# A change to a kernel

A Trainium2 kernel in raw Bass. Each change is traced through the code before it is run; then its result is given, and at the end why.

## The inputs

From the reference program:

~~~python
D_MODEL = 1024
BATCH = 1
SEQ = 256
DEPTH = 2
DEC_BATCH = 8
DEC_SEQ = 1
PAST_LEN = 2048
PAGE_SIZE = 128
D_CONV = D_MODEL // 2
CONV_W = 3
RET_HEADS = 4
RET_DK = 128
RET_DV = 128
D_RET = RET_HEADS * RET_DK
RET_CHUNK = 128
ROPE_BASE = 10000.0
D_FF = 3584
N_EXPERTS = 8
TOP_K = 2
D_EXPERT = 3584
D_PLE = 256
EPS = 1e-6
N_IN = 3 * D_CONV + 4 * D_RET + 2 * D_MODEL
N_DENSE = (DEPTH + 1) // 2
N_MOE = DEPTH // 2
kernel_name = "hybrid_conv_retention_moe_decoder_step"
_drawn_inputs = setup_inputs
def setup_inputs(seed: int = 0) -> dict:
    key = jax.random.key(seed)
    ks = jax.random.split(key, 32)
    f32 = jnp.float32
    nrm = lambda k, shape, scale: jax.random.normal(k, shape, f32) * scale
    gain = lambda k, shape: 1.0 + 0.02 * jax.random.normal(k, shape, f32)
    return {
        "x_prompt": nrm(ks[0], (BATCH, SEQ, D_MODEL), 1.0),
        "x_sample": nrm(ks[1], (DEC_BATCH, DEC_SEQ, D_MODEL), 1.0),
        "state_conv": nrm(ks[2], (DEPTH, DEC_BATCH, CONV_W - 1, D_CONV), 1.0),
        "state_ret": nrm(ks[3], (DEPTH, DEC_BATCH, RET_HEADS, RET_DK, RET_DV), 0.1),
        "p_prompt": nrm(ks[4], (DEPTH, BATCH, SEQ, D_PLE), 1.0),
        "p_sample": nrm(ks[5], (DEPTH, DEC_BATCH, DEC_SEQ, D_PLE), 1.0),
        "norm_mix_g": gain(ks[6], (DEPTH, D_MODEL)),
        "w_in": nrm(ks[7], (DEPTH, D_MODEL, N_IN), D_MODEL ** -0.5),
        "conv_w": nrm(ks[8], (DEPTH, CONV_W, D_CONV), CONV_W ** -0.5),
        "w_conv_out": nrm(ks[9], (DEPTH, D_CONV, D_MODEL), D_CONV ** -0.5),
        "w_ret_out": nrm(ks[10], (DEPTH, RET_HEADS * RET_DV, D_MODEL), (RET_HEADS * RET_DV) ** -0.5),
        "w_o": nrm(ks[11], (DEPTH, D_MODEL, D_MODEL), D_MODEL ** -0.5),
        "norm_ffn_g": gain(ks[12], (DEPTH, D_MODEL)),
        "w_dense_gu": nrm(ks[13], (N_DENSE, D_MODEL, 2 * D_FF), D_MODEL ** -0.5),
        "w_dense_down": nrm(ks[14], (N_DENSE, D_FF, D_MODEL), D_FF ** -0.5),
        "w_router": nrm(ks[15], (N_MOE, D_MODEL, N_EXPERTS), D_MODEL ** -0.5),
        "w_exp_gu": nrm(ks[16], (N_MOE, N_EXPERTS, D_MODEL, 2 * D_EXPERT), D_MODEL ** -0.5),
        "w_exp_down": nrm(ks[17], (N_MOE, N_EXPERTS, D_EXPERT, D_MODEL), D_EXPERT ** -0.5),
        "norm_ple_g": gain(ks[18], (DEPTH, D_MODEL)),
        "w_ple": nrm(ks[19], (DEPTH, D_PLE, D_MODEL), D_PLE ** -0.5),
        "w_ple_gate": nrm(ks[20], (DEPTH, D_MODEL, D_MODEL), D_MODEL ** -0.5),
        "norm_final_g": gain(ks[21], (D_MODEL,)),
    }
def setup_inputs(seed=0):
    import zlib
    import numpy as np
    out = dict(_drawn_inputs(seed))
    spreads = {}
    factors = {'norm_ple_g': 5.186, 'norm_final_g': 2.73}
    for name, (base, spread) in spreads.items():
        noise = np.random.default_rng([zlib.crc32(name.encode()), seed]).standard_normal(out[name].shape)
        drawn = base * np.exp(spread * noise) if base else spread * noise
        out[name] = __import__('jax').numpy.asarray(drawn.astype(out[name].dtype))
    for name, factor in factors.items():
        out[name] = (out[name] * factor).astype(out[name].dtype)
    return out
~~~

## The kernel

This version passes the check below. Parts that the changes do not touch are left out, as marked.

~~~python
import numpy as np
import concourse.bass as bass
from concourse import mybir
from contextlib import ExitStack
D = 1024
SEQ = 256
NB = 8
T = SEQ + NB
KT = D // 128
DC = 512
NH = 4
DK = 128
DR = NH * DK
DFF = 3584
NE = 8
# ... lines 16 to 19 left out
TT = 88
# ... lines 21 to 24 left out
C_ID, C_ONE, C_CENT = 0, 128, 256
C_COS, C_SIN = 384, 384 + T
C_DEC = C_SIN + T
C_KD = C_DEC + NH * SEQ
C_EYE24 = C_KD + NH * 2
C_M1, C_M2 = C_EYE24 + 8, C_EYE24 + 9
# ... lines 31 to 37 stand in the diff
    c[:, C_ID:C_ID + 128] = np.eye(128)
    c[:, C_ONE:C_ONE + 128] = 1.0
    c[:, C_CENT:C_CENT + 128] = np.eye(128) - 1.0 / DK
    half = DK // 2
    inv = (10000.0 ** (-np.arange(half) / half)).astype(np.float32)
    pos = np.concatenate([np.arange(SEQ), np.full(NB, PAST)]).astype(np.float32)
    ang = (pos[None, :] * inv[:, None]).astype(np.float32).astype(np.float64)
    c[:half, C_COS:C_COS + T] = np.cos(ang)
    c[half:, C_COS:C_COS + T] = np.cos(ang)
    c[:half, C_SIN:C_SIN + T] = np.sin(ang)
    c[half:, C_SIN:C_SIN + T] = -np.sin(ang)
    m = np.arange(128)[:, None]
    l = np.arange(SEQ)[None, :]
    s = DK ** -0.5
    for h in range(NH):
        lg = float(np.log(np.float32(GAMMA[h])))
        d = np.where(l >= m, np.exp(np.maximum(l - m, 0) * lg), 0.0) * s
        c[:, C_DEC + h * SEQ:C_DEC + (h + 1) * SEQ] = d
        for i in range(2):
            c[:, C_KD + 2 * h + i] = np.exp((SEQ - 1 - 128 * i - m[:, 0]) * lg) * s
    c[:24, C_EYE24:C_EYE24 + 8] = np.tile(np.eye(8), (3, 1))
    c[8:16, C_M1] = 1.0
    c[16:24, C_M2] = s
# ... lines 61 to 66 stand in the diff
    b, at = [], 0
    for l in range(DEPTH):
        s = {}
# ... lines 70 to 81 left out
ITEMS = 3 * NE
def tile_bases():
    b, at = [], 10
    for l in range(DEPTH):
        s = {}
        rows = [("in", 28), ("conv", 8), ("gate", 16), ("ret", 8), ("pw", 8), ("o", 8)]
        if l == 0:
            rows += [("gu0", 28), ("down0", 8), ("gu1", 28), ("down1", 8)]
        for name, n in rows + [("pg", 8)]:
# ... lines 91 to 96 left out
GAIN = {0: 0, 3: 8, 1: 16, 4: 24, 2: 32, 5: 40, 6: 48}
CONVW = 56
def program(nc, A, O):
    F32, F32R, I32, U32 = mybir.dt.float32, mybir.dt.float32r, mybir.dt.int32, mybir.dt.uint32
    ALU, ACT = mybir.AluOpType, mybir.ActivationFunctionType
    ds = bass.ds
    es = ExitStack()
    with es:
        def sb(name, shape, dt=F32):
            return es.enter_context(nc.sbuf_tensor(name, shape, dt))
        def sem(name):
            return es.enter_context(nc.semaphore(name))
        raw = sb("raw", [128, RAW, CH])
        whi = sb("whi", [128, CAST, CH], F32R)
        wlo = sb("wlo", [128, CAST, CH], F32R)
        x = sb("x", [128, KT, T])
        xh = sb("xh", [128, KT * T], F32R)
        xl = sb("xl", [128, KT * T], F32R)
        con = sb("con", [128, NCONST])
        idr = sb("idr", [128, 128], F32R)
        vec = sb("vec", [128, 80])
        cst = sb("cst", [128, DEPTH, 4, 16])
        ph = sb("ph", [128, 4, T], F32R)
        pl = sb("pl", [128, 4, T], F32R)
        ub = sb("ub", [128, 4, 2 + SEQ])
        us = sb("us", [128, 4, NB])
        cbt = sb("cbt", [128, 4, 18])
        rstd = sb("rstd", [128, T])
        sq = sb("sq", [128, T])
        sacc = sb("sacc", [128, T])
        FR = 28 * T
        fr_at = nc.sbuf_usable_end - FR * 4
        fr_at -= fr_at % 32
        fr = nc.alloc_sbuf_tensor_at("fr", [128, FR], F32R, offset=fr_at)
        scr = nc.alloc_sbuf_tensor_at("scr", [128, 20 * T], F32, offset=fr_at + 8 * T * 4)
        pg_ = nc.alloc_sbuf_tensor_at("pg_", [128, 8 * T], F32, offset=fr_at)
        z_at = fr_at - FR * 4
        z_at -= z_at % 32
        z = nc.alloc_sbuf_tensor_at("z", [128, FR], F32, offset=z_at)
        p2 = nc.alloc_sbuf_tensor_at("p2", [128, 16 * T], F32R, offset=z_at)
        PS = es.enter_context(nc.psum_tensor("PS", [128, 8, 512], F32))
        ident = con[:, C_ID:C_ID + 128]
        ones = con[:, C_ONE:C_ONE + 128]
        centre = con[:, C_CENT:C_CENT + 128]
        cos = con[:, C_COS:C_COS + T]
        sin = con[:, C_SIN:C_SIN + T]
        dec = con[:, C_DEC:C_DEC + NH * SEQ].rearrange("p (h l) -> p h l", h=NH)
        kd = con[:, C_KD:C_KD + 8]
        eye24 = con[0:24, C_EYE24:C_EYE24 + 8]
        m1, m2 = con[0:24, C_M1:C_M1 + 1], con[0:24, C_M2:C_M2 + 1]
        iota = con[0:TT, C_IOTA:C_IOTA + 128]
# ... lines 148 to 153 stand in the diff
        xlt = xl[:, :].rearrange("p (t c) -> p t c", c=T)
        p2t = p2[:, :].rearrange("p (t c) -> p t c", c=T)
        ph2t, pl2t = p2t[:, 0:8, :], p2t[:, 8:16, :]
# ... lines 157 to 159 left out
        xtok = z[0:TT, 0:3 * D].rearrange("p (t f) -> p t f", t=3)
# ... lines 161 to 176 left out
        gdiag = scr[:, 0:1024].rearrange("p (k c) -> p k c", k=KT)
        frs = sb("frs", [TT, 3, 3])
        FIN_BANK = ((3, 4), (5, 6), (7, 0))
        LAST_BANK = (5, 6, 2, 3, 4, 5, 6, 2)
# ... lines 181 to 184 left out
        gstat = scr[0:TT, 5184:5208].rearrange("p (a n) -> p a n", a=2)
        htok_h = fr[0:TT, 0:3072].rearrange("p (t f) -> p t f", t=3)
        htok_l = fr[0:TT, 3072:6144].rearrange("p (t f) -> p t f", t=3)
# ... lines 188 to 194 stand in the diff
        selT = pl[:, 0, :]
        sgm, aam = z[:, 0:512], z[:, 512:1024]
        wrr = sb("wrr", [128, 64])
        rt = z[0:TT, 1600:2200]
        wr2 = sb("wr2", [128, 128], F32R)
# ... lines 200 to 202 left out
        posm = sb("posm", [TT, 3, ITEMS + 1])
        rg = sb("rg", [TT, 3, 2 + ITEMS])
# ... lines 205 to 211 stand in the diff
        in_vec, in_crow, in_p, p_ready, p_lo = (sem("in_vec"), sem("in_crow"), sem("in_p"),
                                                sem("p_ready"), sem("p_lo"))
# ... lines 214 to 217 left out
        pool_chain, dve_chain = sem("pool_chain"), sem("dve_chain")
# ... lines 219 to 242 left out
        logit_ready, route_act, route_dve, rank_ready, routed = (
            sem("logit_ready"), sem("route_act"), sem("route_dve"), sem("rank_ready"), sem("routed"))
# ... lines 245 to 250 stand in the diff
            sem("table_ready"), sem("slot_rs"), sem("slot_gate"), sem("selT_ready"), sem("selT_done"))
# ... lines 252 to 258 stand in the diff
        sq2_ready, lgT_ready, lgT_done, count_ready = (sem("sq2_ready"), sem("lgT_ready"),
                                                       sem("lgT_done"), sem("count_ready"))
        sq_root = sb("sq_root", [128, T])
        nwt = sb("nwt", [128, T])
        epsb = sb("epsb", [128, 1])
        sgate = sb("sgate", [128, 1])
# ... lines 265 to 268 left out
        def x_at(norm, j):
            if norm == 5:
                return moe_done, j + 1
# ... lines 272 to 280 left out
        assert nc.sbuf_base <= z_at, (nc.sbuf_base, z_at)
        block = es.enter_context(nc.Block())
        def ple_loads(sp, load, rows, l, turns):
            b = CB[l]
            for i in range(4):
                load(b["pg"] + i, rows(A["w_ple_gate"][l], 8)[:, :, 256 * i:256 * i + 256], turns)
# ... lines 287 to 320 left out
        def _(sp):
# ... lines 322 to 327 left out
            sp.dma_start(con[:, 0:256], A["constants"][:, 0:256]).then_inc(in_id, 16)
# ... lines 329 to 333 left out
            def rows(w, nk):
                return w.rearrange("(k p) n -> p k n", p=128)[:, 0:nk, :]
            for l in range(DEPTH):
                b = CB[l]
                win = rows(A["w_in"][l], 8)
                if l == 0:
                    for i in range(14):
# ... lines 341 to 344 left out
                        if i == 4:
                            sp.dma_start(con[:, 256:], A["constants"][:, 256:]).then_inc(in_con, 16)
# ... lines 347 to 401 left out
        def _(pool):
            n_chain = [0]
            def link(ins):
                n_chain[0] += 1
                ins.then_inc(pool_chain, 1)
                pool.wait_ge(pool_chain, n_chain[0])
            def squares(norm):
                tiles = {0: 5, 5: 5, 6: 6}.get(norm, KT)
# ... lines 410 to 433 left out
            for l in range(DEPTH):
# ... lines 435 to 463 left out
                pool.nop().then_inc(cbt_ready, 1)
# ... lines 465 to 488 left out
                for j in range(KT):
                    pool.wait_ge(tile_taken, t["ret"] + j + 1)
                    pool.tensor_tensor(zt[:, j, :], zt[:, j, :], zt[:, 16 + j, :], ALU.add).then_inc(m32, 1)
# ... lines 492 to 495 left out
            pool.wait_ge(tokh_done, 6)
            pool.wait_ge(tokl_done, 6)
# ... lines 498 to 515 stand in the diff
            pool.wait_ge(out_right, 2)
            pool.dma_start(O["y_prompt"][0, TT:2 * TT, :], xtok[:, 1, :]).then_inc(out_mid, 16)
            pool.wait_ge(out_mid, 16)
# ... lines 519 to 522 left out
        def dense_act(act, cast, root, split_x):
# ... lines 524 to 530 left out
            def hi(q, pos, turns=0):
                act.wait_ge(f_act, 1 + q + 3 * turns)
                dst = frt[:, ds(turns * 6 + 2 * pos, 2), :]
                nc.scalar.activation(dst, ffn_tiles(q)[2], ACT.Copy).then_inc(f_hi, 1)
# ... lines 535 to 555 left out
        def ple_act(act, cast, root, split_x, l, turns=0):
# ... lines 557 to 562 left out
            for i in range(4):
# ... lines 564 to 569 left out
                if last and i == 1:
                    for k in range(KT):
                        nc.scalar.activation(gdiag[:, k, :], ident, ACT.Copy,
                                             scale=vec[:, GAIN[6] + k:GAIN[6] + k + 1]).then_inc(gdiag_done, 1)
# ... lines 574 to 579 left out
        def after(eng, sem_, n):
            if not (isinstance(n, int) and n <= 0):
                eng.wait_ge(sem_, n)
        def moe_act(act, cast, root, split_x):
            b = CB[1]["ffn"]
            act.wait_ge(in_wr, 16)
            nc.scalar.activation(wrh[:, :], wrr[:, :], ACT.Copy).then_inc(wr_hi, 1)
            act.wait_ge(logit_ready, 1)
            nc.scalar.activation(rt[:, 0:3], PS[0:TT, 7, 24:27], ACT.Sqrt, bias=epsb[0:TT, :],
                                 scale=1.0 / D).then_inc(route_act, 1)
            def token(i):
                act.wait_ge(tok_ready, 2 * i + 1)
                nc.scalar.activation(htok_h[:, i // 2, 512 * (i % 2):512 * (i % 2) + 512],
                                     PS[0:TT, 3 + i % 2, :], ACT.Copy).then_inc(tokh_done, 1)
# ... lines 594 to 597 left out
            def gathered():
                act.wait_ge(gath_ready, 1)
                nc.scalar.activation(gx[:, 0:512], PS[:, 5, :], ACT.Copy).then_inc(gx_left, 1)
            def turned(it):
                for i in range(2):
                    act.wait_ge(gT_ready, it * 2 + i + 1)
                    nc.scalar.activation(gh[:, 512 * i:512 * i + 512], PS[:, 5 + i, :], ACT.Copy).then_inc(gh_done, 1)
            def gate(m):
                act.wait_ge(g_ready, m + 1)
                nc.scalar.activation(sgm, PS[:, 2, :], ACT.Silu, scale=srs[:, 0:1]).then_inc(sg_done, 1)
            def hi(m):
                act.wait_ge(aT_ready, m + 1)
                nc.scalar.activation(actT_h, PS[:, 4, :], ACT.Copy).then_inc(aTh_done, 1)
            def hi_half(m, i):
                act.wait_ge(aT_ready, m + 1)
                cols = slice(256 * i, 256 * i + 256)
# ... lines 614 to 622 stand in the diff
                        outputs(back)
                    if s == 4 and fetch is not None:
                        turned(fetch)
                    if s == 5 and tail:
                        hi_half(m, 0)
                    cast(b + 4 + s + AHEAD, g)
                    if s == 1:
                        after(act, aa_done, m)
                        gate(m)
                        hi(m - 1)
# ... lines 633 to 639 left out
            def item(it, back, fetch):
                group(it * 7, it * 7 + 1, back=back)
                with act.Fori(0, 4) as j:
                    group(it * 7 + 1 + j, it * 7 + 2 + j)
                group(it * 7 + 5, it * 7 + 6, fetch=fetch, tail=fetch is None)
            act.wait_ge(routed, 1)
            n = act.value_load(passes[0:1, 0:1], min_val=1, max_val=3)
            most = act.value_load(passes[0:1, 1:2], min_val=NE - 2, max_val=ITEMS - 2)
            last = most + 1
# ... lines 649 to 657 left out
            with act.Fori(0, most) as before:
                item(before + 1, before, before + 2)
                boundary(before + 1)
            item(last, most, None)
# ... lines 662 to 665 left out
            for i in range(2):
                act.wait_ge(*((y_ready, last + 1) if i else (y_left, 1)))
                nc.scalar.activation(yh[:, 512 * i:512 * i + 512], PS[:, i, :], ACT.Copy,
                                     scale=sgate[:, 0:1]).then_inc(yh_done, 1)
# ... lines 670 to 676 left out
        def _(act):
            def cast(c, turns=0):
# ... lines 679 to 681 left out
                nc.scalar.activation(whi[:, c % CAST, :], raw[:, c % RAW, :], ACT.Copy).then_inc(hi_done, 1)
            def split_x(norm, tiles=range(KT)):
                for j in tiles:
                    act.wait_ge(*x_at(norm, j))
                    nc.scalar.activation((ph2t if norm == 2 else xht)[:, j, :], x[:, j, :], ACT.Copy,
                                         scale=vec[:, GAIN[norm] + j:GAIN[norm] + j + 1]).then_inc(xh_ready, 1)
            def root(norm):
# ... lines 689 to 692 left out
                nc.scalar.activation(sq_root[:, :], PS[:, 3, 0:T], ACT.Sqrt, bias=epsb[:, :],
                                     scale=1.0 / D).then_inc(root_ready, 1)
# ... lines 695 to 701 left out
            nc.scalar.activation(idr[:, :], ident, ACT.Copy).then_inc(idr_done, 1)
# ... lines 703 to 708 left out
            for l in range(DEPTH):
# ... lines 710 to 713 left out
                for i in range(1, 14):
                    cast(b["in"] + i + AHEAD)
                    if l == 0 and i == 5:
                        act.wait_ge(p_ready, 1)
                        nc.scalar.activation(ph[:, :, :], PS[:, 4:8, 0:T], ACT.Copy).then_inc(p_hi, 1)
                act.wait_ge(a32, l + 1)
                nc.scalar.activation(fr[:, 0:4 * T], CHt, ACT.Copy).then_inc(a_hi, 1)
# ... lines 721 to 724 left out
                nc.scalar.activation(cout, PS[0:18, 7, 0:512], ACT.Copy).then_inc(cout_ready, 1)
# ... lines 726 to 730 left out
                for s in range(SLOTS):
                    if s < NH:
                        h = s
                        act.wait_ge(bank3_ready, 6 * l + s + 1)
                        for i in range(2):
                            nc.scalar.activation(ktok[:, 128 * i:128 * i + 128], PS[:, 3, 128 * i:128 * i + 128], ACT.Copy,
                                                 scale=kd[:, 2 * h + i:2 * h + i + 1]).then_inc(ktok_ready, 1)
                        nc.scalar.activation(kst, PS[0:24, 3, 256:384], ACT.Copy, scale=m1).then_inc(ktok_ready, 1)
                        nc.scalar.activation(kraw, PS[0:24, 3, 256:384], ACT.Copy).then_inc(kraw_ready, 1)
                    if 2 <= s < NH + 2:
                        act.wait_ge(bank3_ready, 6 * l + s + 1)
                        nc.scalar.activation(Qt[:, s - 2, SEQ:T], PS[:, 3, 384:384 + NB], ACT.Copy).then_inc(os_taken, 1)
                    if 1 <= s < NH + 1:
                        act.wait_ge(o_ready, 4 * l + s)
                        nc.scalar.activation(so[:, s - 1, :], PS[:, 5, 384:512], ACT.Copy).then_inc(so_ready, 1)
                        nc.scalar.activation(Qt[:, s - 1, 0:SEQ], PS[:, 5, 0:SEQ], ACT.Copy).then_inc(o_taken, 1)
                    if s == 6:
                        act.wait_ge(cent_ready, l + 1)
                        nc.scalar.activation(Qt, PS[:, 4:8, 0:T], ACT.Copy).then_inc(oc_ready, 1)
                    if s == 7:
                        act.wait_ge(var_ready, l + 1)
                        nc.scalar.activation(gstat[:, 0, :], PS[0:TT, 3, 0:12], ACT.Sqrt, bias=epsb[0:TT, :],
                                             scale=1.0 / DK).then_inc(groot_ready, 1)
# ... lines 754 to 756 left out
                    if s < 2:
                        for j in range(4 * s, 4 * s + 4):
                            p = t["conv"] + j
                            act.wait_ge(tile_ready, p + 1)
                            nc.scalar.activation(zt[:, j, :], PS[:, p % RING, 0:T], ACT.Copy).then_inc(tile_taken, 1)
# ... lines 762 to 765 left out
                    if s == 8:
                        act.wait_ge(r32, l + 1)
                        nc.scalar.activation(fr[:, 0:4 * T], Qt, ACT.Copy).then_inc(r_hi, 1)
# ... lines 769 to 773 left out
                def m_round(j):
                    act.wait_ge(m32, 8 * l + j + 1)
                    nc.scalar.activation(frt[:, 8 + j, :], zt[:, j, :], ACT.Copy).then_inc(m_hi, 1)
                def take_pw(j):
                    p = t["pw"] + j
                    act.wait_ge(tile_ready, p + 1)
                    nc.scalar.activation(zt[:, 20 + j, :], PS[:, p % RING, 0:T], ACT.Copy).then_inc(tile_taken, 1)
# ... lines 781 to 802 left out
            nc.scalar.activation(frs[:, 0, :], PS[0:TT, 1, 0:3], ACT.Sqrt, bias=epsb[0:TT, :],
                                 scale=1.0 / D).then_inc(root_ready, 1)
            act.wait_ge(frs_ready, 1)
            for i in range(3):
                act.wait_ge(finT_ready, 1)
                nc.scalar.activation(xtok[:, i, 0:512], PS[0:TT, FIN_BANK[i][0], :], ACT.Copy,
                                     scale=frs[:, 1, i:i + 1]).then_inc(out_left, 1)
# ... lines 810 to 812 left out
        def dense_dve(dve, v, cast, recip, take, split_x):
# ... lines 814 to 839 left out
            for hf in range(2):
# ... lines 841 to 847 left out
                for i in range(8):
# ... lines 849 to 853 left out
                    v.tensor_tensor(x[:, i, :], PS[:, p % RING, 0:T], x[:, i, :], ALU.add).then_inc(tile_taken, 1)
                    dve.wait_ge(tile_taken, p + 1)
            split_x(16, 2, 7)
        def ple_dve(dve, v, cast, recip, take, split_x, l, turns=0):
            b, t = CB[l], TB[l]
            last = l == DEPTH - 1
            def add(j):
# ... lines 861 to 864 left out
                v.tensor_tensor(x[:, j, :], x[:, j, :], pg_tile(l, j), ALU.add).then_inc(x_ready, 1)
# ... lines 866 to 888 left out
        def moe_dve(dve, v, cast, recip, take, split_x, link, n_chain, newton, more_squares):
# ... lines 890 to 917 left out
            for i in range(3):
                v.max_index(idx[:, i, :], top[:, i, :], lg[:, i, :]).then_inc(dve_chain, 1)
# ... lines 920 to 930 left out
            for i in range(2):
                ins = v.tensor_tensor(eq[:, i], iota8.unsqueeze(1).to_broadcast([TT, 3, 8]),
                                      idf[:, :, i:i + 1].to_broadcast([TT, 3, 8]), ALU.is_equal)
# ... lines 934 to 936 left out
            v.tensor_tensor(mask, eq[:, 0], eq[:, 1], ALU.add).then_inc(route_dve, 1)
# ... lines 938 to 941 left out
            link(v.tensor_scalar(posm[:, :, 0:NE], PS[0:TT, 7, 32:56].rearrange("p (t e) -> p t e", t=3),
                                 10000.0, None, ALU.add))
            link(v.tensor_tensor(posm[:, :, 0:NE], posm[:, :, 0:NE], mask, ALU.mult))
            link(v.tensor_scalar(posm[:, :, 0:NE], posm[:, :, 0:NE], -10000.0, None, ALU.add))
            def select(it):
                for i in range(3):
                    v.tensor_scalar(sel[:, i, :], iota, posm[:, i, it if isinstance(it, slice) else ds(it, 1)],
                                    None, ALU.is_equal).then_inc(sel_ready, 1)
            select(slice(0, 1))
            dve.wait_ge(route_act, 2)
            link(v.tensor_tensor(den, ex[:, :, 0], ex[:, :, 1], ALU.add))
            link(v.reciprocal(rden, den))
            link(v.tensor_tensor(gt, ex, rden.unsqueeze(2).to_broadcast([TT, 3, 2]), ALU.mult))
            for i in range(2):
                link(v.tensor_tensor(gm[:, i], eq[:, i], gt[:, :, i:i + 1].to_broadcast([TT, 3, 8]), ALU.mult))
            for ps in range(3):
                v.tensor_tensor(rg[:, :, 2 + NE * ps:2 + NE * ps + NE], gm[:, 0], gm[:, 1], ALU.add).then_inc(dve_chain, 1)
            n_chain[0] += 3
            dve.wait_ge(count_ready, 1)
            link(v.max(cnt[:, 0:8], PS[0:1, 0, 0:8]))
            link(v.tensor_scalar(cnt[:, 8:9], cnt[:, 0:1], 128.5, 1.0, ALU.is_gt, ALU.add))
            link(v.scalar_tensor_tensor(cnt[:, 9:10], cnt[:, 0:1], 256.5, cnt[:, 8:9], ALU.is_gt, ALU.add))
            v.tensor_scalar(passes[:, 1:2], cnt[:, 9:10], float(NE), -2.0, ALU.mult, ALU.add).then_inc(dve_chain, 1)
            v.tensor_copy(passes[:, 0:1], cnt[:, 9:10]).then_inc(dve_chain, 1)
            for ps in range(1, 3):
                v.tensor_scalar(posm[:, :, NE * ps:NE * ps + NE], posm[:, :, 0:NE], -128.0 * ps, None,
                                ALU.add).then_inc(dve_chain, 1)
            v.tensor_scalar(posm[:, :, ITEMS:ITEMS + 1], posm[:, :, 0:1], -384.0, None, ALU.add).then_inc(dve_chain, 1)
            n_chain[0] += 5
            dve.wait_ge(dve_chain, n_chain[0])
            dve.nop().then_inc(routed, 1)
# ... lines 973 to 975 left out
            def turned(it):
                for i in range(2):
# ... lines 978 to 993 stand in the diff
                v.scalar_tensor_tensor(aam, PS[:, 3, :], srs[:, 0:1], sgm, ALU.mult, ALU.mult).then_inc(aa_done, 1)
            def lo(m):
                dve.wait_ge(aTh_done, m + 1)
                v.tensor_tensor(actT_l, PS[:, 4, :], actT_h.bitcast(F32), ALU.subtract).then_inc(aTl_done, 1)
            def rescale(it):
                dve.wait_ge(table_ready, it + 1)
# ... lines 1000 to 1022 stand in the diff
                        lo_half(m, 0)
                    if s == 2:
                        lo(m - 1)
                    if s == 4 and fetch is not None:
                        turned(fetch)
                    cast(b + 4 + s + AHEAD, g)
                    if s == 4 and not tail:
                        product(m)
# ... lines 1031 to 1048 stand in the diff
                        lo(it * 7 + 6)
                    cast(b + 4 + s + AHEAD, it * 7 + 6)
                    if s == 4:
                        dve.wait_ge(slot_rs, it + 2)
# ... lines 1053 to 1060 stand in the diff
            dve.wait_ge(routed, 1)
            n = dve.value_load(passes[0:1, 0:1], min_val=1, max_val=3)
            most = dve.value_load(passes[0:1, 1:2], min_val=NE - 2, max_val=ITEMS - 2)
            last = most + 1
# ... lines 1065 to 1070 stand in the diff
            product(0)
            item(0, None, 1)
            boundary(0)
            with dve.Fori(0, most) as before:
                item(before + 1, before, before + 2)
                boundary(before + 1)
            item(last, most, None)
# ... lines 1078 to 1086 stand in the diff
            split_x(40, 5, 7)
            dve.wait_ge(moe_done, KT)
            more_squares()
            ple_dve(dve, v, cast, recip, take, split_x, 1, n * (NE * MOE_TURNS))
        @block.vector
        def _(dve):
            v = nc.vector
            n_chain = [0]
            def link(ins):
                n_chain[0] += 1
                ins.then_inc(dve_chain, 1)
                dve.wait_ge(dve_chain, n_chain[0])
# ... lines 1099 to 1107 left out
            def newton(y, ms, last=None):
                link(v.tensor_tensor(ms, ms, y, ALU.mult))
                link(v.scalar_tensor_tensor(ms, ms, -0.5, y, ALU.mult, ALU.mult))
                if last is None:
                    link(v.scalar_tensor_tensor(y, ms, 1.5, y, ALU.add, ALU.mult))
                else:
                    v.scalar_tensor_tensor(y, ms, 1.5, y, ALU.add, ALU.mult).then_inc(last, 1)
            def more_squares():
                v.tensor_tensor(nwt[:, :], x[:, 5, :], x[:, 5, :], ALU.mult).then_inc(dve_chain, 1)
                n_chain[0] += 1
                for j in (6, 7):
                    link(v.tensor_tensor(sq_root[:, :], x[:, j, :], x[:, j, :], ALU.mult))
                    ins = v.tensor_tensor(nwt[:, :], nwt[:, :], sq_root[:, :], ALU.add)
                    if j == 6:
                        link(ins)
                ins.then_inc(sq2_ready, 1)
            def recip(norm):
                k = turn_of(norm)
                dve.wait_ge(root_ready, k + 1)
                v.tensor_scalar(nwt[:, :], PS[:, 3, 0:T], 1.0 / D, EPS, ALU.mult, ALU.add).then_inc(ms_ready, 1)
                link(v.reciprocal(rstd[:, :], sq_root[:, :]))
# ... lines 1129 to 1154 left out
            for l in range(DEPTH):
# ... lines 1156 to 1166 left out
                def rope(X, half, n):
# ... lines 1168 to 1173 left out
                    else:
                        link(v.tensor_tensor(X, X, cos.unsqueeze(1).to_broadcast([128, 4, T]), ALU.mult))
                        v.tensor_tensor(X, X, rtmp, ALU.add).then_inc(rope_ready, 1)
                        dve.wait_ge(rope_ready, n)
                old = cst[:, l, :, :].rearrange("p k (b w) -> p k b w", w=2)
                def conv(tap):
                    for j in range(4):
                        w = vec[:, CONVW + 12 * l + 4 * tap + j:CONVW + 12 * l + 4 * tap + j + 1]
                        yp, ys = CCt[:, j, 0:SEQ], CCt[:, j, SEQ:T]
# ... lines 1183 to 1185 left out
                        else:
                            v.scalar_tensor_tensor(yp, ub[:, j, tap:tap + SEQ], w, yp, ALU.mult, ALU.add).then_inc(dve_chain, 1)
# ... lines 1188 to 1191 left out
                for i in range(14):
                    w_in(i)
                    if i in (6, 7, 8):
# ... lines 1195 to 1197 left out
                        if i == 8:
                            dve.nop().then_inc(y_conv, 1)
# ... lines 1200 to 1212 left out
                for s in range(SLOTS):
                    if 1 <= s < NH + 1:
                        r = 4 * l + s - 1
                        def state(hf):
                            dve.wait_ge(kv_outer, 2 * r + hf + 1)
                            S = St[r % 2][:, 512 * hf:512 * hf + 512]
                            v.scalar_tensor_tensor(S, S, float(np.float32(GAMMA[s - 1])), PS[:, 7, :],
                                                   ALU.mult, ALU.add).then_inc(s_new, 1)
# ... lines 1221 to 1288 left out
                for i in range(4):
# ... lines 1290 to 1292 left out
                    for j in (2 * i, 2 * i + 1):
                        p = t["o"] + j
                        dve.wait_ge(tile_ready, p + 1)
                        v.tensor_tensor(x[:, j, :], PS[:, p % RING, 0:T], x[:, j, :], ALU.add).then_inc(tile_taken, 1)
# ... lines 1297 to 1327 left out
        def moe_pe(pe, ready, three, chunk, stat):
# ... lines 1329 to 1356 left out
            for i in range(6):
                for (src, bank, done) in ((xht, 3 + i % 2, tokh_done), (xlt, 5 + i % 2, tokl_done)):
                    if i > 1:
                        pe.wait_ge(done, i - 1)
# ... lines 1361 to 1374 left out
            def turn_operands(it):
                for h, done in enumerate((gx_left, gx_right)):
                    if isinstance(it, int) and it == 0:
                        pe.wait_ge(done, 1)
# ... lines 1379 to 1384 left out
            def up(c, s, bank, turns, done=None):
# ... lines 1386 to 1395 left out
                if s == 1:
                    ins.then_inc(done, 1)
            def down_chunk(c, turns, s, first, last, halves=False):
# ... lines 1399 to 1402 left out
                for n, (k, h) in enumerate(order):
# ... lines 1404 to 1408 left out
                    ins = mm(PS[:, h, :], ah, wh, start=first and kk == 0, stop=False)
# ... lines 1410 to 1417 left out
            def down(c, turns, first, last):
                for s in range(2):
                    down_chunk(c, turns, s, first, last)
            def turn(m):
                pe.wait_ge(aa_done, m + 1)
# ... lines 1423 to 1437 stand in the diff
                ins.then_inc(table_ready, 1)
            def turn_sel(it):
                pe.wait_ge(slot_gate, it + 1)
                for i in range(3):
# ... lines 1442 to 1448 stand in the diff
                    pe.wait_ge(gl_done, fetch * 2 + 2)
                after(pe, sg_done, m)
                up(c, 0, 2, g)
# ... lines 1452 to 1473 stand in the diff
                    down_chunk(c + 4, g, 0, False, False)
                    turn(m)
                    down_chunk(c + 4, g, 1, False, False)
                else:
# ... lines 1478 to 1485 stand in the diff
            def boundary(it):
                group(it * 7 + 6, it * 7 + 7, fetch=it + 1, new=True, last=True)
# ... lines 1488 to 1494 left out
            most = pe.value_load(passes[0:1, 1:2], min_val=NE - 2, max_val=ITEMS - 2)
            last = most + 1
# ... lines 1497 to 1505 left out
            with pe.Fori(0, most) as before:
                item(before + 1, before, before + 2)
                boundary(before + 1)
            item(last, most, None)
# ... lines 1510 to 1519 stand in the diff
            for k in range(KT):
                pe.wait_ge(xl_ready, 40 + k + 1)
# ... lines 1522 to 1527 left out
            for i in range(1, 4):
                c = CB[1]["pg"] + i
                ready(c, turns)
                for h in range(2):
# ... lines 1532 to 1534 left out
                    for k in range(KT):
# ... lines 1536 to 1543 left out
        def _(pe):
# ... lines 1545 to 1551 left out
            def three(out, wh, wl, ah, al, first, last, begins=False):
                ins = mm(out, wh, ah, start=first, stop=False)
# ... lines 1554 to 1557 left out
            def chunk(c, p, nk, nt, ah, al, turns=0, turns12=0, each=None, norm=None):
                ready(c, turns)
                W = nt * 128
                for n in range(nt):
                    out = free(p + n, turns12)
                    for k in range(nk):
                        if each is not None and n == 0:
# ... lines 1565 to 1646 left out
            nc.tensor.transpose(PS[:, 0, 0:56], vrow, con[0:56, C_ID:C_ID + 56]).then_inc(tile_ready, 1)
# ... lines 1648 to 1785 left out
            pe.wait_ge(gdiag_done, KT)
# ... lines 1787 to 1823 left out
~~~

## The check

Each version is built for the chip and then run in the instruction-level simulator with its race detector on. The run must end, and the outputs must be finite and agree with the reference within bounds. A version can fail by a data race, a semaphore race, a deadlock, NaN or inf, wrong values, a read of memory that it has not written, or a refusal by the build. The simulator fills memory that was never written with NaN and refuses most reads of bytes that still belong to an earlier tile.

## Change 1, to the kernel above

~~~diff
--- before.py
+++ after.py
@@ -31,7 +31,8 @@
 C_IOTA = C_EYE24 + 10
 C_TRI = C_IOTA + 128
 C_ROW = C_TRI + TT
-NCONST = C_ROW + 3
+C_SLOT = C_ROW + 3
+NCONST = C_SLOT + 1
 GAMMA = [1.0 - 2.0 ** (-5.0 - h) for h in range(NH)]
 def constants():
     c = np.zeros((128, NCONST), np.float32)
@@ -61,6 +62,7 @@
     c[:, C_IOTA:C_IOTA + 128] = np.arange(128)[None, :]
     t = np.arange(TT)
     c[:TT, C_TRI:C_TRI + TT] = (t[:, None] < t[None, :])
+    c[:, C_SLOT] = 3 * TT + 1 + np.arange(128)
     c[:TT, C_ROW:C_ROW + 3] = t[:, None] + TT * np.arange(3)[None, :] + 1
     return c
 def chunk_bases():
@@ -148,6 +150,7 @@
         iota8 = con[0:TT, C_IOTA:C_IOTA + 8]
         tri = con[0:TT, C_TRI:C_TRI + TT]
         row1 = con[0:TT, C_ROW:C_ROW + 3]
+        slot1 = con[:, C_SLOT:C_SLOT + 1]
         zt = z[:, :].rearrange("p (t c) -> p t c", c=T)
         frt = fr[:, :].rearrange("p (t c) -> p t c", c=T)
         xht = xh[:, :].rearrange("p (t c) -> p t c", c=T)
@@ -188,7 +191,10 @@
         actT_h, actT_l = fr[:, 6144:6656], fr[:, 6656:7168]
         gx = z[:, 3072:3072 + D]
         hsum = scr[0:TT, 960:960 + 3 * D].rearrange("p (t f) -> p t f", t=3)
+        NROW = 3 * TT + 128
         hrow = nc.dram_tensor("normed_rows", (3 * TT, D), F32, kind="Internal").ap()
+        yrow = nc.dram_tensor("expert_rows", (NROW, D), F32, kind="Internal").ap()
+        ys = z[:, 4096:4096 + D]
         gh, gl = xh[:, 0:D], xl[:, 0:D]
         yh, yl = xh[:, D:2 * D], xl[:, D:2 * D]
         sel = ph[0:TT, 0:2, :].rearrange("p a t -> p (a t)")[:, 0:384].rearrange("p (i s) -> p i s", i=3)
@@ -205,7 +211,9 @@
         srs = sb("srs", [128, 1])
         passes = sb("passes", [1, 2], I32)
         gidx = sb("gidx", [128, 1], U32)
-        idx = sb("idx", [TT, 3, 8], U32)
+        sidx = sb("sidx", [128, 1], U32)
+        gone = sb("gone", [128, 1])
+        idx = nc.alloc_sbuf_tensor_at("idx", [TT, 3, 8], U32, offset=z_at + 1904 * 4)
         raw_landed = [sem(f"raw_landed{i}") for i in range(RAW)]
         hi_done, lo_done, chunk_begun = sem("hi_done"), sem("lo_done"), sem("chunk_begun")
         in_con, in_id, in_x, in_wr = sem("in_con"), sem("in_id"), sem("in_x"), sem("in_wr")
@@ -245,6 +253,9 @@
         sel_ready, gath_ready, gx_left, gx_right = (sem("sel_ready"), sem("gath_ready"), sem("gx_left"),
                                                     sem("gx_right"))
         gT_ready, gh_done, gl_done = sem("gT_ready"), sem("gh_done"), sem("gl_done")
+        zero_done, yrow_out, sidx_done, ys_done, ys_go, ys_sent = (sem("zero_done"), sem("yrow_out"), sem("sidx_done"),
+                                                                   sem("ys_done"), sem("ys_go"), sem("ys_sent"))
+        acc_in, accT_ready, acc_added = sem("acc_in"), sem("accT_ready"), sem("acc_added")
         hsum_done, hrow_out, gidx_done, gx_go, gx_in = (sem("hsum_done"), sem("hrow_out"), sem("gidx_done"),
                                                         sem("gx_go"), sem("gx_in"))
         table_ready, slot_rs, slot_gate, selT_ready, selT_done = (
@@ -252,7 +263,7 @@
         g_ready, u_rdy, sg_done, aa_done = (sem("g_ready"), sem("u_rdy"), sem("sg_done"), sem("aa_done"))
         aT_ready, aTh_done, aTl_done = sem("aT_ready"), sem("aTh_done"), sem("aTl_done")
         y_ready, yh_done, yl_done = sem("y_ready"), sem("yh_done"), sem("yl_done")
-        scat_ready, scat_taken, moe_done = sem("scat_ready"), sem("scat_taken"), sem("moe_done")
+        scat_ready, moe_done = sem("scat_ready"), sem("moe_done")
         gdiag_done, finT_ready, frs_ready, out_left, out_right, out_sent = (
             sem("gdiag_done"), sem("finT_ready"), sem("frs_ready"), sem("out_left"),
             sem("out_right"), sem("out_sent"))
@@ -498,18 +509,37 @@
             pool.wait_ge(gath_ready, 2)
             pool.tensor_tensor(hsum, htok_h.bitcast(F32), htok_l.bitcast(F32), ALU.add).then_inc(hsum_done, 1)
             pool.wait_ge(hsum_done, 1)
-            pool.dma_start(hrow.rearrange("(t p) f -> p t f", p=TT), hsum).then_inc(hrow_out, 16)
-            pool.wait_ge(hrow_out, 16)
+            def store(rows, done):
+                pool.dma_start(rows[0:3 * TT, :].rearrange("(t p) f -> p t f", p=TT), hsum).then_inc(done, 16)
+                pool.wait_ge(done, 16)
+            store(hrow, hrow_out)
+            pool.memset(hsum, 0.0).then_inc(zero_done, 1)
+            pool.wait_ge(zero_done, 1)
+            store(yrow, yrow_out)
+            pool.dma_start(yrow[3 * TT:3 * TT + 64, :], hsum[0:64, 0, :]).then_inc(yrow_out, 16)
+            pool.dma_start(yrow[3 * TT + 64:NROW, :], hsum[0:64, 0, :]).then_inc(yrow_out, 16)
+            pool.wait_ge(yrow_out, 48)
             def fetch_rows(it):
-                pool.wait_ge(gidx_done, it)
+                pool.wait_ge(gidx_done, it + 1)
                 pool.wait_ge(gT_ready, it * 2)
                 pool.nop().then_inc(gx_go, 1)
                 pool.indirect_dma_start(gx, None, hrow, bass.IndirectOffsetOnAxis(gidx[:, 0:1], 0)).then_inc(gx_in, 16)
+            def add_rows(it):
+                pool.wait_ge(sidx_done, it + 1)
+                pool.wait_ge(ys_done, it * 2 + 2)
+                pool.nop().then_inc(ys_go, 1)
+                pool.indirect_dma_start(yrow, bass.IndirectOffsetOnAxis(sidx[:, 0:1], 0), ys, None,
+                                        compute_op=ALU.add).then_inc(ys_sent, 16)
+                pool.wait_ge(ys_sent, it * 16 + 16)
             pool.wait_ge(routed, 1)
             most = pool.value_load(passes[0:1, 1:2], min_val=NE - 2, max_val=ITEMS - 2)
             with pool.Fori(0, most) as before:
                 fetch_rows(before + 1)
+                add_rows(before)
             fetch_rows(most + 1)
+            add_rows(most)
+            pool.nop().then_inc(ys_go, 1)
+            pool.dma_start(hsum, yrow[0:3 * TT, :].rearrange("(t p) f -> p t f", p=TT)).then_inc(acc_in, 16)
             squares(5)
             squares(6)
             pool.wait_ge(out_left, 2)
@@ -614,9 +644,10 @@
                 nc.scalar.activation(actT_h[:, cols], PS[:, 4, cols], ACT.Copy).then_inc(aTh_done, 1)
             def outputs(it):
                 act.wait_ge(y_ready, it + 1)
+                after(act, ys_sent, it * 16)
                 for i in range(2):
-                    nc.scalar.activation(yh[:, 512 * i:512 * i + 512], PS[:, i, :], ACT.Copy,
-                                         scale=sgate[:, 0:1]).then_inc(yh_done, 1)
+                    nc.scalar.activation(ys[:, 512 * i:512 * i + 512], PS[:, i, :], ACT.Copy,
+                                         scale=sgate[:, 0:1]).then_inc(ys_done, 1)
             def group(g, m, back=None, fetch=None, tail=False):
                 for s in range(6):
                     if s == 0 and back is not None:
@@ -978,16 +1009,16 @@
                     dve.wait_ge(gh_done, it * 2 + i + 1)
                     v.tensor_tensor(gl[:, 512 * i:512 * i + 512], PS[:, 5 + i, :],
                                     gh[:, 512 * i:512 * i + 512].bitcast(F32), ALU.subtract).then_inc(gl_done, 1)
-            def outputs(it):
+            def outputs():
                 for i in range(2):
-                    dve.wait_ge(yh_done, it * 2 + i + 1)
+                    dve.wait_ge(yh_done, i + 1)
                     v.scalar_tensor_tensor(yl[:, 512 * i:512 * i + 512], PS[:, i, :], sgate[:, 0:1],
                                            yh[:, 512 * i:512 * i + 512].bitcast(F32),
                                            ALU.mult, ALU.subtract).then_inc(yl_done, 1)
-            def scattered(it, tiles, banks=(5, 6)):
+            def gathered_sums(tiles):
                 for j in tiles:
-                    dve.wait_ge(scat_ready, it * 8 + j + 1)
-                    v.tensor_tensor(x[:, j, :], PS[:, banks[j % len(banks)], 0:T], x[:, j, :], ALU.add).then_inc(scat_taken, 1)
+                    dve.wait_ge(accT_ready, j + 1)
+                    v.tensor_tensor(x[:, j, :], PS[:, 5 + j % 2, 0:T], x[:, j, :], ALU.add).then_inc(acc_added, 1)
             def product(m):
                 dve.wait_ge(u_rdy, m + 1)
                 dve.wait_ge(sg_done, m + 1)
@@ -1000,23 +1031,27 @@
                 v.tensor_copy(srs[:, :], PS[:, 7, 0:1]).then_inc(slot_rs, 1)
             def rows_of(it):
                 dve.wait_ge(table_ready, it + 1)
+                link(v.tensor_scalar(gone[:, :], PS[:, 7, 1:2], 0.0, slot1, ALU.is_equal, ALU.mult))
+                link(v.scalar_tensor_tensor(gone[:, :], gone[:, :], -1.0, PS[:, 7, 1:2], ALU.add, ALU.add))
                 v.tensor_scalar(gidx[:, :], PS[:, 7, 1:2], -1.0, 0.0, ALU.add, ALU.max).then_inc(gidx_done, 1)
+            def keep_rows(it):
+                dve.wait_ge(gidx_done, it + 1)
+                after(dve, ys_sent, it * 16)
+                v.tensor_copy(sidx[:, :], gone[:, :]).then_inc(sidx_done, 1)
             def regate(it):
                 col = PS[:, 7, 2:3] if isinstance(it, int) else PS[:, 7, ds(it + 2, 1)]
                 v.tensor_copy(sgate[:, :], col).then_inc(slot_gate, 1)
             def reselect(it):
-                dve.wait_ge(selT_ready, it + 1)
+                dve.wait_ge(selT_ready, 1)
                 v.tensor_copy(selT, PS[:, 7, 128:128 + T]).then_inc(selT_done, 1)
-                select(slice(1, 2) if isinstance(it, int) else it + 1)
             def lo_half(m, i):
                 dve.wait_ge(aTh_done, m + 1 + i)
                 cols = slice(256 * i, 256 * i + 256)
                 v.tensor_tensor(actT_l[:, cols], PS[:, 4, cols], actT_h[:, cols].bitcast(F32),
                                 ALU.subtract).then_inc(aTl_done, 1)
-            def group(g, m, it=None, back=None, first=False, second=False, ahead=None, fetch=None, tail=False):
+            def group(g, m, it=None, back=None, first=False, second=False, ahead=None, fetch=None, tail=False,
+                      sums=False, ends=False):
                 for s in range(6):
-                    if s == 0 and first and back is not None:
-                        outputs(back)
                     if s == 4 and tail:
                         product(m)
                     if s == 5 and tail:
@@ -1031,18 +1066,24 @@
                         if fetch is not None:
                             dve.wait_ge(aa_done, m + 1)
                             rescale(fetch)
-                    if back is not None and s in (1, 2):
-                        scattered(back, (4 * second + 2 * s - 2, 4 * second + 2 * s - 1))
+                    if sums and s in (2, 3):
+                        gathered_sums(range(4 * s - 8, 4 * s - 4))
                     if s == 3 and first:
                         if back is not None:
-                            dve.wait_ge(yl_done, back * 2 + 2)
+                            dve.wait_ge(ys_done, back * 2 + 2)
                         regate(it)
                     if s == 3 and ahead is not None:
                         if not isinstance(ahead, int):
                             dve.wait_ge(gx_in, 16 * (ahead - 1))
+                        kept = 0 if isinstance(ahead, int) else ahead - 1
+                        keep_rows(kept)
+                        dve.wait_ge(sidx_done, kept + 1)
                         rows_of(ahead)
-                    if s == 5 and second:
+                    if s == 5 and second and ends:
                         reselect(it)
+                    if s == 5 and second and not ends:
+                        dve.wait_ge(table_ready, it + 1)
+                        select(slice(1, 2) if isinstance(it, int) else it + 1)
             def boundary(it):
                 for s in range(6):
                     if s == 2:
@@ -1053,8 +1094,10 @@
                         product(it * 7 + 7)
             def item(it, back, fetch):
                 group(it * 7, it * 7 + 1, it, back, first=True)
-                group(it * 7 + 1, it * 7 + 2, it, back, second=True)
-                group(it * 7 + 2, it * 7 + 3, ahead=fetch)
+                group(it * 7 + 1, it * 7 + 2, it, back, second=True, ends=fetch is None)
+                group(it * 7 + 2, it * 7 + 3, ahead=fetch, sums=fetch is None)
+                if fetch is None:
+                    keep_rows(it - 1)
                 with dve.Fori(0, 2) as j:
                     group(it * 7 + 3 + j, it * 7 + 4 + j)
                 group(it * 7 + 5, it * 7 + 6, fetch=fetch, tail=fetch is None)
@@ -1065,6 +1108,7 @@
             gathered()
             turned(0)
             rescale(0)
+            rows_of(0)
             for s in range(4):
                 cast(b + s + AHEAD)
             dve.wait_ge(slot_rs, 1)
@@ -1078,9 +1122,10 @@
             lo_half(last * 7 + 6, 1)
             for s in range(2):
                 cast(b + 4 + s + AHEAD, last * 7 + 6)
-            outputs(last)
+            outputs()
+            dve.wait_ge(acc_added, KT)
             for j in range(KT):
-                dve.wait_ge(scat_ready, last * 8 + j + 1)
+                dve.wait_ge(scat_ready, j + 1)
                 v.tensor_tensor(x[:, j, :], PS[:, LAST_BANK[j], 0:T], x[:, j, :], ALU.add).then_inc(moe_done, 1)
                 if j > 0:
                     split_x(40, 5, j - 1)
@@ -1423,15 +1468,22 @@
                 for k in range(4):
                     ins = nc.tensor.transpose(PS[:, 4, 128 * k:128 * k + 128], aam[:, 128 * k:128 * k + 128], ident)
                 ins.then_inc(aT_ready, 1)
-            def scatter(it, tiles, final=False):
+            def scatter(tiles):
                 for j in tiles:
-                    out = PS[:, LAST_BANK[j] if final else 5 + j % 2, 0:T]
-                    if final and j >= 5:
+                    out = PS[:, LAST_BANK[j], 0:T]
+                    if j >= 5:
                         pe.wait_ge(moe_done, j - 4)
-                    elif not final and j >= 2:
-                        pe.wait_ge(scat_taken, it * 8 + j - 1)
                     mm(out, yh[:, 128 * j:128 * j + 128], selT, start=True, stop=False)
                     mm(out, yl[:, 128 * j:128 * j + 128], selT, start=False, stop=True).then_inc(scat_ready, 1)
+            def sums(tiles):
+                pe.wait_ge(acc_in, 16)
+                for j in tiles:
+                    if j >= 2:
+                        pe.wait_ge(acc_added, j - 1)
+                    for i in range(3):
+                        ins = nc.tensor.transpose(PS[:, 5 + j % 2, TT * i:TT * i + TT],
+                                                  hsum[:, i, 128 * j:128 * j + 128], con[0:TT, C_ID:C_ID + TT])
+                    ins.then_inc(accT_ready, 1)
             def table(it):
                 for i in range(3):
                     ins = mm(PS[:, 7, 0:2 + ITEMS], sel[:, i, :].bitcast(F32), rg[:, i, :], start=i == 0, stop=i == 2)
@@ -1442,7 +1494,7 @@
                     ins = mm(PS[:, 7, 128 + TT * i:128 + TT * i + TT], sel[:, i, :], idr[0:TT, 0:TT], start=True, stop=True)
                 ins.then_inc(selT_ready, 1)
             def group(g, m, it=None, back=None, first=False, second=False, ahead=None, fetch=None, new=False,
-                      last=False, tail=False):
+                      last=False, tail=False, adds=False, ends=False):
                 c = b + 4
                 if new:
                     pe.wait_ge(gh_done, fetch * 2 + 2)
@@ -1452,22 +1504,20 @@
                 up(c, 1, 2, g, g_ready)
                 turn(m - 1)
                 if first and back is not None:
-                    pe.wait_ge(yl_done, back * 2 + 2)
-                    pe.wait_ge(selT_done, back + 1)
-                if back is not None:
-                    scatter(back, (4 * second, 4 * second + 1))
+                    pe.wait_ge(ys_done, back * 2 + 2)
+                if adds:
+                    sums(range(4))
                 if ahead is not None:
-                    pe.wait_ge(selT_done, ahead)
+                    pe.wait_ge(slot_gate, ahead)
                     pe.wait_ge(sel_ready, ahead * 3 + 3)
                     table(ahead)
                 up(c + 2, 0, 3, g)
-                if back is not None:
-                    scatter(back, (4 * second + 2, 4 * second + 3))
+                if adds:
+                    sums(range(4, 8))
                 up(c + 2, 1, 3, g, u_rdy)
-                if second:
+                if second and ends:
                     turn_sel(it)
                 if fetch is not None and not new:
-                    after(pe, scat_taken, (fetch - 1) * 8)
                     turn_operands(fetch)
                 pe.wait_ge(aTl_done, m)
                 if tail:
@@ -1478,8 +1528,8 @@
                     down(c + 4, g, first, last)
             def item(it, back, fetch):
                 group(it * 7, it * 7 + 1, it, back, first=True)
-                group(it * 7 + 1, it * 7 + 2, it, back, second=True)
-                group(it * 7 + 2, it * 7 + 3, ahead=fetch)
+                group(it * 7 + 1, it * 7 + 2, it, back, second=True, ends=fetch is None)
+                group(it * 7 + 2, it * 7 + 3, ahead=fetch, adds=fetch is None)
                 with pe.Fori(0, 2) as j:
                     group(it * 7 + 3 + j, it * 7 + 4 + j)
                 group(it * 7 + 5, it * 7 + 6, fetch=fetch, tail=fetch is None)
@@ -1510,10 +1560,12 @@
             for s in range(2):
                 pe.wait_ge(aTl_done, last * 7 + 7 + s)
                 down_chunk(b + 4, last * 7 + 6, s, False, True, halves=s == 1)
-            pe.wait_ge(yl_done, last * 2 + 1)
-            scatter(last, range(4), True)
-            pe.wait_ge(yl_done, last * 2 + 2)
-            scatter(last, range(4, 8), True)
+            pe.wait_ge(acc_added, KT)
+            pe.wait_ge(selT_done, 1)
+            pe.wait_ge(yl_done, 1)
+            scatter(range(4))
+            pe.wait_ge(yl_done, 2)
+            scatter(range(4, 8))
             t, turns = TB[1]["pg"], n * (NE * MOE_TURNS)
             ready(CB[1]["pg"], turns)
             wide = CB[1]["pg"] % CAST
~~~

### Trace

1. The diff, hunk by hunk.
- Constants: adds `C_SLOT`, one column holding 3*TT+1+p, and the view `slot1`.
- Buffers: DRAM `yrow` [392, 1024]; `ys` = z words 4096..5120; new `sidx` and `gone`; `idx` moves to z word 1904.
- Semaphores: adds zero_done, yrow_out, sidx_done, ys_done, ys_go, ys_sent, acc_in, accT_ready and acc_added; drops scat_taken.
- Pool: stores rows, zeroes `hsum`, zeroes `yrow`, then `fetch_rows` and `add_rows` in a loop, and a final load of `hsum`.
- Act: `outputs` now writes `ys`.
- Vector: `outputs`, `gathered_sums`, two `link` calls in `rows_of`, `keep_rows`, `select` moved, `reselect` only at the end, `rows_of(0)` added.
- PE: `scatter` only for the last item, `sums` transposes into banks 5/6, `table` now waits slot_gate.

2. Index arithmetic. NROW = 3*88+128 = 392. For an empty slot PS column 1 is 0, so `gone` = slot1 = 265+p, then minus 1 gives 264+p, at most 391. For a real slot it gives 0+r+1-1 = r. Each index stays inside `yrow`, and unused slots on different partitions get different rows, so the accumulate-add names no row twice within one item.

3. Does the zero fill cover `yrow`? `store(yrow, yrow_out)` writes rows 0..263 and waits 16; two more DMAs write 264..327 and 328..391, and the wait is 48, the full total. The memset of `hsum` follows `store(hrow, hrow_out)`, which waits for its own DMA. All rows are written before the first add.

4. `hsum` is scr word 960, which is fr word 2112+960 = 3072, the place of `htok_l`. It ends at 6144, just below `actT_h`. `ys` ends at 5120 of z's 7392 words and starts where `gx` ends. `idx` takes words 1904..1928, inside `rt` (1600..2200). The carving of `rt` is left out, so that overlap cannot be judged.

5. The pool handshake. Trip 0: `fetch_rows(1)` waits gidx_done 2, from `rows_of(0)` and `rows_of(1)`; `add_rows(0)` waits sidx_done 1 and ys_done 2. Act produces ys_done 2 in item 1, group 0. Item 1's `keep_rows(1)` waits ys_sent 16, which add 0 gives. A middle trip, before=3: `add_rows(3)` waits sidx_done 4 and ys_done 8, and `outputs(4)` waits ys_sent 64. No cycle appears. `ys` is rewritten only after the previous add has landed.

6. The last item calls `keep_rows(it - 1)` again, so `sidx` receives the last item's rows. Could `add_rows(most)` still be reading it? `gathered_sums` comes first in that group and waits accT_ready, whose transposes follow acc_in, whose DMA is issued after the ys_sent wait in `add_rows(most)`. The extra write is ordered and unused.

7. Bank 7. `table(ahead)` waits slot_gate `ahead`, which comes from `regate(ahead-1)`, issued after `rescale(ahead-1)` and `rows_of(ahead-1)` on the strict FIFO Vector queue. `select` overwrites `sel` only after table_ready it+1. For the last item, `turn_sel` reads `sel` with no later `select`. These accesses are ordered.

8. Banks 5 and 6. `sums` for j>=2 waits acc_added j-1, so a bank's previous tile has been taken. Before the final `scatter`, PE waits acc_added 8. The last `turn_operands` outputs were drained by the gh_done/gl_done waits in `boundary`. The Vector engine consumes tiles 0..3 at s=2 and 4..7 at s=3, behind PE work whose casts ran earlier, so no circular wait is visible.

9. The chain on `gone`. The lines are `link(v.tensor_scalar(gone[:, :], ...))` and `link(v.scalar_tensor_tensor(gone[:, :], gone[:, :], -1.0, ...))`. The second reads what the first wrote. `link` does `n_chain[0] += 1`, increments dve_chain by 1 and waits for the Python number `n_chain[0]`. Is that number right on every call? `rows_of(0)` and `rows_of(1)` are straight-line: with N links before, they wait N+1..N+4 and those are exact.

10. The third traced call sits in `item(before + 1, before, before + 2)` within `with dve.Fori(0, most)`. The body is traced once, so its waits are the constants N+5 and N+6, while dve_chain grows at run time. `most` is between NE-2 = 6 and 22, so the loop always has at least six trips.
- Trip 0: dve_chain goes to N+5, wait N+5; then N+6, wait N+6. Exact.
- Trip 1: dve_chain stands at N+6 on entry. The first instruction is issued, the wait for N+5 is already met, and the second reads `gone` with no completion wait. The same holds for its own wait.
- Trip 5: the value on entry is N+14, and the waits are still N+5 and N+6.

11. Does something else order the pair? No instruction or other wait stands between them; the gidx_done increment comes after both. The Trainium skill (VectorE, the DRAIN section) states that the pipeline flush does not make a same-engine read-after-write safe, and that a semaphore or an intervening op is needed. A [128,1] result used at once by the next op is close to the stale case measured there. The second op also overwrites the first op's destination.

12. The damage continues after the loop. dve_chain leads `n_chain[0]` by 2*(most-1), at least 10. The later `more_squares` waits, with `nwt` and `sq_root` read straight after being written, and the `recip` links are then met before their own instruction completes. The printed code has no reset of dve_chain between them.

13. Weighing. Address ranges, fills, bank reuse and the pool handshake hold as far as printed; the carving of `rt` stays unseen. The constant chain wait in a run-time loop fails on every schedule, first at the second trip of the Vector loop, as an unordered write and read of `gone`. The semaphore itself is only a stale threshold; what a race detector should report is the memory pair. The forecast is a data race.

Verdict before the run: it fails with a data race (chance of passing: 7 in 100).

### Result

The version failed with a data race.

~~~text
RaceCondition: Single-core race (core 0)
READ(gone) without proper synchronization with prior op WRITE(gone) which is DVE instruction #841, but this READ is only synchronized with DVE instructions through #840.
Prior Instruction I-4775 : DVE TensorScalarPtr wait:S[table_ready]>=R[DVE_tmp_4772] out=[dt.float32@gone_set:[[1, 128], [1, 1]]] in=[dt.float32@PS_set+3585:[[4096, 128], [1, 1]], 0, dt.float32@con_set+2173:[[2174, 128], [1, 1]]] op0=AluOpType.is_equal reverse0=False op1=AluOpType.mult reverse1=False apply_transpose=False is_tensor_scalar_addr=False is_scalar_tensor_tensor=False is_tensor_tensor_scan=False negate_second_output=False  update:S[dve_chain]++1
Current Instruction I-4777 : DVE TensorScalarPtr wait:S[dve_chain]>=127 out=[dt.float32@gone_set:[[1, 128], [1, 1]]] in=[dt.float32@gone_set:[[1, 128], [1, 1]], -1, dt.float32@PS_set+3585:[[4096, 128], [1, 1]]] op0=AluOpType.add reverse0=False op1=AluOpType.add reverse1=False apply_transpose=False is_tensor_scalar_addr=False is_scalar_tensor_tensor=True is_tensor_tensor_scan=False negate_second_output=False  update:S[dve_chain]++1
~~~

## Trying a fix

Step 10 found this fault: I-4777 reads `gone` behind the traced constant `dve_chain>=127`, so I-4775, DVE #841, is uncovered. A repair can use a threshold that follows `it`; a separate semaphore also stops the loop from inflating `dve_chain`, which cures step 12's later waits.

~~~diff
--- before.py
+++ after.py
@@ -257,4 +257,5 @@
                                                                    sem("ys_done"), sem("ys_go"), sem("ys_sent"))
         acc_in, accT_ready, acc_added = sem("acc_in"), sem("accT_ready"), sem("acc_added")
+        gone_done = sem("gone_done")
         hsum_done, hrow_out, gidx_done, gx_go, gx_in = (sem("hsum_done"), sem("hrow_out"), sem("gidx_done"),
                                                         sem("gx_go"), sem("gx_in"))
@@ -1032,6 +1033,8 @@
             def rows_of(it):
                 dve.wait_ge(table_ready, it + 1)
-                link(v.tensor_scalar(gone[:, :], PS[:, 7, 1:2], 0.0, slot1, ALU.is_equal, ALU.mult))
-                link(v.scalar_tensor_tensor(gone[:, :], gone[:, :], -1.0, PS[:, 7, 1:2], ALU.add, ALU.add))
+                v.tensor_scalar(gone[:, :], PS[:, 7, 1:2], 0.0, slot1, ALU.is_equal, ALU.mult).then_inc(gone_done, 1)
+                dve.wait_ge(gone_done, it * 2 + 1)
+                v.scalar_tensor_tensor(gone[:, :], gone[:, :], -1.0, PS[:, 7, 1:2], ALU.add, ALU.add).then_inc(gone_done, 1)
+                dve.wait_ge(gone_done, it * 2 + 2)
                 v.tensor_scalar(gidx[:, :], PS[:, 7, 1:2], -1.0, 0.0, ALU.add, ALU.max).then_inc(gidx_done, 1)
             def keep_rows(it):
~~~

`rows_of` runs for 0, 1 and then `before + 2`, once each, so two increments per call make `it * 2 + 1` and `it * 2 + 2` exact on every trip. `dve_chain` again grows only in straight-line code, and its later constants hold. The patch costs one semaphore and two run-time thresholds. The main remaining risk is a fault hidden behind the first, such as `idx` inside `rt`; a pass is more likely than not. Chance of passing: 77 in 100.

The patched version deadlocked.

~~~text
DeadlockException: Deadlock detected!
simulate(): machine quiescent with 24 timeline(s) still parked — deadlock:
  core 0 I-12213: parked on DeviceAcquire { device: Engine { engine: PE, component: WAIT_STAGE }, role: OTHER, parts: DeviceParts { mask: 65535, mode: 0 } }
  core 0 I-12213: parked on SemWait { wait: SyncWait { sync_type: semaphore, id: 206, ant_name: Some("acc_added"), wait_mode: sem_ge_imm, wait_value: Some(1), wait_reg: None }, receive_overhead_ns: 29 }
  core 0 I-12214: parked on DeviceAcquire { device: Engine { engine: PE, component: WAIT_STAGE }, role: OTHER, parts: DeviceParts { mask: 65535, mode: 0 } }
  core 0 I-12215: parked on DeviceAcquire { device: Engine { engine: PE, component: WAIT_STAGE }, role: OTHER, parts: DeviceParts { mask: 65535, mode: 0 } }
[cut]
~~~

### A second try, on top of the first

The `gone` race is gone; a deadlock it hid now shows. The printed, cut message has PE's I-12213 parked on `acc_added` >= 1, the wait of tile 2 in `sums(range(4))`, before chunk `c + 2`. The Vector engine takes tile 0 only at `s in (2, 3)`, after `cast(b + 4 + s + AHEAD, g)` for `s == 2`. Likely that cast waits for chunk `c + 2` to begin and free its slot; `cast` is left out. The second half has the same shape. Step 8 missed this. The earlier `scatter` issued two tiles per stop, needing only tiles taken a stop or a group before. A repair needs that spacing; groups 1 and 2 of the last item give it, while merely taking at `s == 1` may not suffice.

~~~diff
--- before.py
+++ after.py
@@ -1054,5 +1054,5 @@
                                 ALU.subtract).then_inc(aTl_done, 1)
             def group(g, m, it=None, back=None, first=False, second=False, ahead=None, fetch=None, tail=False,
-                      sums=False, ends=False):
+                      sums=None, ends=False):
                 for s in range(6):
                     if s == 4 and tail:
@@ -1070,6 +1070,6 @@
                             dve.wait_ge(aa_done, m + 1)
                             rescale(fetch)
-                    if sums and s in (2, 3):
-                        gathered_sums(range(4 * s - 8, 4 * s - 4))
+                    if sums is not None and s in (1, 2):
+                        gathered_sums((sums + 2 * s - 2, sums + 2 * s - 1))
                     if s == 3 and first:
                         if back is not None:
@@ -1098,6 +1098,7 @@
             def item(it, back, fetch):
                 group(it * 7, it * 7 + 1, it, back, first=True)
-                group(it * 7 + 1, it * 7 + 2, it, back, second=True, ends=fetch is None)
-                group(it * 7 + 2, it * 7 + 3, ahead=fetch, sums=fetch is None)
+                group(it * 7 + 1, it * 7 + 2, it, back, second=True, ends=fetch is None,
+                      sums=0 if fetch is None else None)
+                group(it * 7 + 2, it * 7 + 3, ahead=fetch, sums=4 if fetch is None else None)
                 if fetch is None:
                     keep_rows(it - 1)
@@ -1498,5 +1499,5 @@
                 ins.then_inc(selT_ready, 1)
             def group(g, m, it=None, back=None, first=False, second=False, ahead=None, fetch=None, new=False,
-                      last=False, tail=False, adds=False, ends=False):
+                      last=False, tail=False, adds=None, ends=False):
                 c = b + 4
                 if new:
@@ -1509,6 +1510,6 @@
                 if first and back is not None:
                     pe.wait_ge(ys_done, back * 2 + 2)
-                if adds:
-                    sums(range(4))
+                if adds is not None:
+                    sums((adds, adds + 1))
                 if ahead is not None:
                     pe.wait_ge(slot_gate, ahead)
@@ -1516,6 +1517,6 @@
                     table(ahead)
                 up(c + 2, 0, 3, g)
-                if adds:
-                    sums(range(4, 8))
+                if adds is not None:
+                    sums((adds + 2, adds + 3))
                 up(c + 2, 1, 3, g, u_rdy)
                 if second and ends:
@@ -1532,6 +1533,7 @@
             def item(it, back, fetch):
                 group(it * 7, it * 7 + 1, it, back, first=True)
-                group(it * 7 + 1, it * 7 + 2, it, back, second=True, ends=fetch is None)
-                group(it * 7 + 2, it * 7 + 3, ahead=fetch, adds=fetch is None)
+                group(it * 7 + 1, it * 7 + 2, it, back, second=True, ends=fetch is None,
+                      adds=0 if fetch is None else None)
+                group(it * 7 + 2, it * 7 + 3, ahead=fetch, adds=4 if fetch is None else None)
                 with pe.Fori(0, 2) as j:
                     group(it * 7 + 3 + j, it * 7 + 4 + j)
~~~

Tiles 0 and 1 need no `acc_added` wait; tiles 2 and 3 follow the first chunk of `c + 2` and need tiles taken at `s == 1`; tiles 4 and 5 need those of the group before. That is the spacing of the earlier `scatter`. `acc_in` is now awaited one group sooner, but it needs only `ys_done` from group 0 and an earlier `sidx_done`. A later overlap in `rt` or wrong values may still hide, so a pass is likely but not sure. Chance of passing: 77 in 100.

The patched version passed the check.

The run confirms both mends together in the simulator, not on a chip. Each `gone` pair gets thresholds that follow `it`, and the circular wait at `sums` is broken. The `cast` link is a guess at left-out lines, and the split over groups 1 and 2 was not tested alone. That a repair needs that spacing is more than the run shows: it shows only that the spacing, with the takes at `s in (1, 2)`, is enough. It gives up a group of room for the `acc_in` load. "needs only" is false: `fetch_rows(most + 1)` also waits for `gidx_done` and `gT_ready`.

## Why change 1 failed

Race: a wait inside a body traced once that must cover work of its own trip needs a threshold that follows the trip, or a count that starts again on each trip. The code gives this: `link` waits for a Python number, while `then_inc` runs on every trip. Before the change, `rows_of` held no `link`, and its one op wrote `gidx` straight from PSUM, so no such pair stood in the loop.

Deadlock: an engine may wait in mid-stream only for work that its partner reaches without that engine's later work. The old `scatter` put two tiles between chunks, and the waits of each pair looked back to earlier pairs. `sums(range(4))` put four there and waited inside them, with the take one turn later. That the take hung on the next chunk through `cast` is likely, not printed.

A chip could be harmed by the race: the Trainium skill's VectorE page says the drain does not make a same-engine read-after-write safe without a semaphore or an intervening op. Not run on a chip.

The trace in hindsight. The forecast of a data race was right. Step 10 decided it: the constants N+5 and N+6 against a count that grows by two a trip. The first link's threshold is N+5, so N is 122. The recounts hold: 264+p up to 391, 48 on `yrow_out`, N+14 on entry to trip 5, a lead of at least 10.

Step 8 is refuted where it finds no circular wait: with the race mended, the run deadlocked in `sums`. Its phrase "behind PE work whose casts ran earlier" was the unproven part, since `cast` is left out; step 13 relied on it in letting bank reuse hold.

The patched version keeps the `idx` placement of step 4, which settles that doubt for the simulator. Step 12's stale waits were not run to; the patched version does not have them, because its loop adds nothing to `dve_chain`.

To carry over. When a helper that waits on a Python-side counter is called in a body traced once for a run-time loop, compare its fixed threshold with the semaphore's value on the second trip, above all where the next op on the same engine reads the result. Then, for each wait that holds up a stream in the middle, list what the partner must finish before it answers, and check that none of that lies behind the wait.
